# A change to a kernel

A Trainium2 kernel in Tile. Each change is traced through the code before it is run; then its result is given, and at the end why.

## The inputs

From the reference program:

~~~python
D_MODEL = 1024
BATCH = 1
SEQ = 512
DEPTH = 1
N_META = 16
BLOCK = 128
MLA_HEADS = 8
QK_NOPE = 64
QK_ROPE = 32
V_HEAD = 64
Q_LORA = 256
KV_LORA = 128
ROPE_THETA = 10000.0
MLA_WIDTH = MLA_HEADS * V_HEAD
CONV_CH = 512
CONV_K = 31
CONV_WIDTH = CONV_CH
MIX_WIDTH = MLA_WIDTH + CONV_WIDTH
IN_COLS = 2 * CONV_CH + Q_LORA + KV_LORA + QK_ROPE
N_KEYS = 128
N_EXPERTS = N_KEYS * N_KEYS
PEER_HEADS = 8
PEER_DK = 128
PEER_DK_HALF = PEER_DK // 2
PEER_TOPK = 16
PEER_CHUNK = 128
NORM_EPS = 1e-6
DEPTH_2 = 2
N_A_LAYERS = DEPTH_2 // 2
N_B_LAYERS = DEPTH_2 - N_A_LAYERS
CONV_WIDTH_2 = 3
FFN_HIDDEN = -(-8 * D_MODEL // (3 * 256)) * 256
N_HEADS = 16
N_KV_GROUPS = 4
HEADS_PER_GROUP = N_HEADS // N_KV_GROUPS
HEAD_DIM = 64
L_CMP = 32
D_CMP = 16
L_SLC = 64
N_SEL = 16
WINDOW = 512
CMP_HIDDEN = 256
Q_BLOCK = 64
N_KV_SETS = 6
RMS_EPS = 1e-5
NEG_INF = -1e30
FORCE_BONUS = 1e4
_drawn_inputs = setup_inputs
def setup_inputs(seed=0):
    out = dict(first_inputs(seed))
    for name, value in second_inputs(seed + 1).items():
        if name != "x":
            out[name + "_2"] = value
    return out
def setup_inputs(seed=0):
    import zlib
    import numpy as np
    out = dict(_drawn_inputs(seed))
    spreads = {}
    factors = {'g_q': 3.397,
     'b_conv_ln': 3.054,
     'g_out_attn': 3.25,
     'g_out_conv': 3.24,
     'g_ffn_norm': 7.147,
     'kv_norm_2': 8.0,
     'cmp_pe_k_2': 22.827,
     'cmp_pe_v_2': 60.604,
     'b_norm_2': 8.0,
     'f_norm_2': 3.506}
    for name, (base, spread) in spreads.items():
        noise = np.random.default_rng([zlib.crc32(name.encode()), seed]).standard_normal(out[name].shape)
        drawn = base * np.exp(spread * noise) if base else spread * noise
        out[name] = __import__('jax').numpy.asarray(drawn.astype(out[name].dtype))
    for name, factor in factors.items():
        out[name] = (out[name] * factor).astype(out[name].dtype)
    return out
~~~

## The kernel

This version passes the check below. Parts that the changes do not touch are left out, as marked.

~~~python
import math
from contextlib import ExitStack
import numpy as np
import concourse.bass as bass
import concourse.tile as tile
from concourse import mybir
F32 = mybir.dt.float32
F32R = mybir.dt.float32r
F16 = mybir.dt.float16
U32 = mybir.dt.uint32
AF = mybir.ActivationFunctionType
OP = mybir.AluOpType
# ... lines 13 to 47 left out
SUB = 16
GROUPS = ((64, 2), (64, 2))
TD = T - sum(n for n, _ in GROUPS)
NSB = TD // SUB
# ... lines 52 to 84 left out
class Stream:
# ... lines 86 to 91 left out
    def pump(self, load_to, split_to):
        nc = self.nc
        while self.nload < min(load_to + 1, len(self.pieces)):
            src = self.pieces[self.nload]
            n = src.shape[-1]
# ... lines 97 to 100 left out
        while self.nsplit < min(split_to + 1, len(self.pieces)):
# ... lines 102 to 104 left out
            nc.scalar.copy(hi[:, :n], t[:, :n])
# ... lines 106 to 117 left out
    V, S, PE, GP = nc.vector, nc.scalar, nc.tensor, nc.gpsimd
# ... lines 119 to 122 left out
def _body(tc, nc, V, S, PE, GP, A, out, upto, tap, ctx):
    def pool(stack, name, bufs=1, **kw):
# ... lines 125 to 128 left out
    wraw = pool(ctx, "wraw", 3)
# ... lines 130 to 144 left out
        for tag, banks, bufs in PSUM_SETS[kind]:
# ... lines 146 to 217 left out
    def split(hi, lo, src, g):
        if g is None:
            S.copy(hi, src)
            V.tensor_tensor(lo, src, r32(hi), op=OP.subtract)
        else:
            S.activation(hi, src, AF.Copy, scale=g)
# ... lines 224 to 246 left out
    class Norm:
# ... lines 248 to 250 left out
        def add(self, src, g=1.0, eng=None):
            if self.first:
                S.activation(self.acc[:, :self.n], src, AF.Square, scale=g)
# ... lines 254 to 256 left out
            S.activation(sq[:, :self.n], src, AF.Square, scale=g)
# ... lines 258 to 265 left out
        def rows_fin(self, dim, e):
# ... lines 267 to 270 left out
            for m, c in parts:
                S.activation(sd[:m, c], self.ps[:m, c], AF.Sqrt, bias=eps[:m, e:e + 1], scale=1.0 / dim)
# ... lines 273 to 275 left out
        def spread(self, r, name="rq", ps=None, own=None):
# ... lines 277 to 282 left out
            S.copy(rb[:, :T], ps[:, :T])
            if self.n > T:
# ... lines 285 to 287 left out
                S.copy(rb[:, T:], ps[:, :m])
# ... lines 289 to 297 left out
    qa = pool(st0, "qa")
    def zt(i, dtype=F32):
        return qa.tile([128, 2, T], dtype, name=f"z{i}")
# ... lines 301 to 307 left out
    with ExitStack() as st:
        b1 = pool(st, "b1")
        wk = pool(st, "wk", 2)
# ... lines 311 to 342 left out
        def glu_b(pb):
            tb = wk.tile([128, TP], F32, name="tb")
            V.tensor_tensor(h2(tb), halves(pb), h2(rB), op=OP.mult)
            sg = wk.tile([128, TP], F32, name="sg")
            S.activation(sg, tb, AF.Tanh, scale=0.5)
            return sg
        def glu_a(j, sg, pa):
            ta = wk.tile([128, TP], F32, name="tb")
# ... lines 351 to 360 left out
        def conv_a(j, n):
            both = j in CB
            acc = wk.tile([128, T], F32, name="cva", bufs=1) if both else cacc[j]
            for i in range(n):
                w = col("conv_w", 31 * j + i)
                if i == 0:
                    S.activation(acc, cb[:, j, 0:T], AF.Identity, scale=w, bias=0.0 if both else col("conv_b", j))
                else:
                    t = wk.tile([128, T], F32, name="tap", bufs=4)
                    S.activation(t, cb[:, j, i:i + T], AF.Copy, scale=w)
# ... lines 371 to 404 left out
        def conv_norm():
# ... lines 406 to 411 left out
            mu = wk.tile([128, T], F32, name="sg")
            S.activation(mu, ps[:, :T], AF.Copy, scale=1.0 / 512)
# ... lines 414 to 433 left out
            for j in range(4):
                S.activation(cacc[j], cacc[j], AF.Silu, bias=col("b_ln", j), scale=col("g_ln", j))
# ... lines 436 to 465 left out
        V.tensor_tensor(h2(ckv), halves(ps), h2(rB), op=OP.mult)
# ... lines 467 to 476 left out
        krf = wk.tile([64, TP], F32, name="tb")
# ... lines 478 to 483 left out
        kr2 = wk.tile([32, TP], F32, name="sg")
        V.tensor_tensor(kr1, krf[0:32], tab[0:32, 0], op=OP.mult)
        V.tensor_tensor(kr2, krf[32:64], tab[32:64, 1], op=OP.mult)
        V.tensor_tensor(kr1, kr1, kr2, op=OP.add)
# ... lines 488 to 490 left out
        for u in range(2):
            wuq = get()
            for j in range(4):
                ps = gemm(wuq, cqh, cql, 2, j * 256)
                if u == 0:
                    if j % 2 == 0:
                        t1 = wk.tile([128, T], F32, name="tb")
                        V.tensor_tensor(t1, ps, tab[:, 0, M0:], op=OP.mult)
                    else:
                        t2 = wk.tile([128, T], F32, name="sg")
# ... lines 501 to 505 left out
                else:
                    S.activation(qh(2 * j)[0:64], ps[0:64], AF.Copy, scale=-sc)
# ... lines 508 to 515 left out
        for c in range(4):
            ps = gemm_tp(w, 1, kvh, kvl, c * 128)
            S.copy(h2(kh[0:64, 2 * c]), halves(ps)[0:64])
            V.tensor_copy(h2(kh[0:64, 2 * c + 1]), halves(ps)[64:128])
        for b in range(4):
# ... lines 521 to 525 left out
            (V.tensor_copy if b % 2 else S.copy)(vt[b], ps)
        ps = bank()
        PE.matmul(ps[:M0], lhsT=ckv[:, T:], rhs=w[2][:, 512:], start=True, stop=True)
        S.copy(vm, ps[:M0])
# ... lines 530 to 563 left out
        def at_s(h):
# ... lines 565 to 578 left out
            for i in range(4):
# ... lines 580 to 582 left out
                if i < 3:
                    V.tensor_tensor_reduce(x, in0=views[i], in1=tri[:, TP - L:], scale=1.0, scalar=3.0e38,
                                           op0=OP.add, op1=OP.min, accum_out=m0)
                else:
                    V.tensor_tensor_reduce(x[:, :M0], in0=sA[:, 416:432], in1=tri[:, :M0], scale=1.0, scalar=3.0e38,
                                           op0=OP.add, op1=OP.min, accum_out=m0)
                    V.tensor_tensor_reduce(x[:, M0:], in0=sD, in1=tri[:, M0:], scale=1.0, scalar=m0,
                                           op0=OP.add, op1=OP.min, accum_out=m0)
                S.activation(x, x, AF.Exp, bias=sm4[:, 0, i:i + 1], scale=-1.0, accum_out=sm4[:, 1, i:i + 1])
# ... lines 592 to 599 left out
        def at_t(h, b):
# ... lines 601 to 610 left out
            (V.tensor_copy if b in MC else S.copy)(PT[:, TO[b]:TO[b] + n], pt[:, :n])
            if b == 3:
                S.copy(PT[:M0, TO[4]:TO[4] + 128], pt[:M0, n:n + 128])
# ... lines 614 to 676 left out
    with ExitStack() as st:
        with st0 as st1:
            with ExitStack() as st2:
# ... lines 680 to 683 left out
                def product(X, n, rname, step, evac, il, ir):
                    todo, rb, pss = [], None, {}
                    def part(d, ks):
# ... lines 687 to 699 left out
                    part(0, range(il))
                    if ir > 4:
                        part(1, range(ir - 4))
                    n.rows_mm()
                    rr = n.rows_fin(512, 0)
                    part(0, range(il, 4))
                    step()
                    part(1, range(max(ir - 4, 0), SL))
                    rb = n.spread(rr, rname)[:, :T]
                    part(1, range(SL, 4))
                    done(0)
                    done(1)
                    for d in range(2, 8):
                        part(d, range(4))
# ... lines 714 to 720 left out
                def enter_p(d):
                    S.activation(xgh[:, d], H[d], AF.Copy, scale=col("g_ffn", d))
# ... lines 723 to 782 left out
                def scores(h, qT):
# ... lines 784 to 790 left out
                    for i in range(4):
                        S.activation(sS[2 * i + h // 4][:, h % 4].rearrange("p a n -> p (a n)"), ps[:, i * 256:(i + 1) * 256],
                                     AF.Copy, scale=r4[:, i:i + 1])
                def norm_x(k):
# ... lines 795 to 797 left out
                    S.copy(xg[:, k], tn[:, 384:])
                for h in range(8):
# ... lines 800 to 802 left out
                    S.copy(qT, ps)
# ... lines 804 to 825 left out
                for a, (t0, n, P) in enumerate(groups):
                    for b in range(P):
                        (V.tensor_copy if b else S.copy)(xt[a][b * n:b * n + n], ps[t0 - 384:t0 - 384 + n])
            ig = pool(st1, "ig")
            wk = pool(st1, "wk2", 2)
            iop = ig.tile([128, 128, 2], F16, name="iop")
            nc.gpsimd.dma_start(iop, A["iop"])
            dr = pool(ctx, "dr", 1, space=bass.MemoryType.DRAM)
            gd = dr.tile([NSB, 128, 128, SUB], F32, name="gd")
# ... lines 835 to 845 left out
            def pick(eg):
                for a, (t0, n, P) in enumerate(groups):
                    ps = bank()
                    PE.matmul(ps[:, :256], lhsT=dup[:, a], rhs=eg.rearrange("p a n -> p (a n)"), start=True, stop=True)
# ... lines 850 to 870 left out
                loaded = GB - 1
                yield
                for n, (a, v, j) in enumerate(todo):
                    while loaded < min(len(todo), n + gp["la"] + 1):
                        load(*todo[loaded])
                        loaded += 1
                    g = tiles.pop(0)
                    t0, m, P = groups[a]
                    L = 128 // P
                    if not v:
                        V.scalar_tensor_tensor(g, g, 1.0, xt[a], op0=OP.mult, op1=OP.mult,
                                               accum_out=gdt[:, a, j:j + 1])
                        if j == L - 1:
                            S.activation(gdt[:, a, :L], gdt[:, a, :L], AF.Gelu)
                            V.tensor_tensor(gdt[:, a, :L], gdt[:, a, :L], gga[:, a, :L], op=OP.mult)
                    elif j == 0:
                        gac[a] = gx.tile([128, 1024], F32, name="xt", bufs=len(GROUPS))
                        V.tensor_scalar(gac[a], g, gdt[:, a, 0:1], None, op0=OP.mult)
                    else:
                        V.scalar_tensor_tensor(gac[a], g, gdt[:, a, j:j + 1], gac[a], op0=OP.mult, op1=OP.add)
                    yield
                    if v and j == L - 1:
                        ps = bank()
                        for k in range(8):
                            PE.matmul(ps[:, k * m:(k + 1) * m], lhsT=gac[a][:, k * 128:(k + 1) * 128],
                                      rhs=fold[:, a, :m], start=True, stop=True)
                        h = hT[:, :, M0 + t0:M0 + t0 + m]
                        V.tensor_tensor(h, ps[:, :8 * m].rearrange("p (k t) -> p k t", k=8), h, op=OP.add)
            fold = gx.tile([128, len(GROUPS), 64], F32, name="fold")
            for a, (t0, n, P) in enumerate(groups):
                V.tensor_reduce(fold[:, a, :n], ident.rearrange("p (b t) -> p t b", b=P), op=OP.add, axis=AX.X)
            gat, gac = [], {}
            gp = {"pk": None, "la": GB - 1, "n": 0}
            def gstep(n=1):
                for _ in range(n):
                    if gat and next(gat[0], 1):
                        gat.pop(0)
            def route(i):
                yield from first.pop(i) if i in first else rank(i, range(0, 8, 2))
                sv, si, ts, tp = rk.pop(i)
                tpf = tp.rearrange("p h k -> p (h k)")
                ii = wk.tile([128, 8, 128], U32, name="ol")[:, :4]
                V.tensor_scalar(ii[:, 0], tpf, 4, None, op0=OP.logical_shift_right)
                V.tensor_scalar(ii[:, 1], tpf, 15, None, op0=OP.bitwise_and)
                V.tensor_scalar(ii[:, 2], tpf, 2, None, op0=OP.logical_shift_right)
                V.tensor_scalar(ii[:, 3], tpf, 3, None, op0=OP.bitwise_and)
                yield 0.6
                fl = wk.tile([128, 16, 128], F16, name="oh")[:, :5]
                V.tensor_copy(fl[:, 0:4], ii)
                V.tensor_scalar(fl[:, 4], tpf, 64, None, op0=OP.is_ge)
                V.tensor_scalar(fl[:, 2], fl[:, 2], -12.0, None, op0=OP.add)
                V.tensor_tensor(fl[:, 2:4], fl[:, 2:4], fl[:, 0:2], op=OP.subtract)
                V.tensor_tensor(fl[:, 2:4], fl[:, 2:4], fl[:, 4, None].to_broadcast([128, 2, 128]), op=OP.mult)
                V.tensor_tensor(fl[:, 0:2], fl[:, 0:2], fl[:, 2:4], op=OP.add)
                id01 = wk.tile([128, 3, 128], F32, name="id01", bufs=1)
                ge = id01[:, 2].rearrange("p (h k) -> p h k", h=8)
                V.tensor_tensor(ge, ts, ts[:, :, 0:1].to_broadcast([128, 8, 16]), op=OP.subtract)
                yield 2.2
                S.activation(ge, ge, AF.Exp)
                for p in range(2):
                    sif = wk.tile([128, 16, 8, 2], F16, name="sif", bufs=1)
                    S.copy(sif, si[:, :, p].rearrange("p h a -> p a h")[:, :, :, None]
                           .to_broadcast([128, 16, 8, 2]))
                    eq = wk.tile([128, 16, 128], F16, name="o0", bufs=1)
                    V.tensor_tensor(eq.rearrange("p a (n t) -> p a n t", t=2),
                                    fl[:, p].rearrange("p (n t) -> p n t", t=2)[:, None]
                                    .to_broadcast([128, 16, 64, 2]),
                                    iop[:, 0:16, None, :].to_broadcast([128, 16, 64, 2]), op=OP.is_equal)
                    yield 1.3
                    e = eq.rearrange("p a (h k t) -> p (a h) k t", h=8, t=2)
                    V.tensor_tensor(e, e, sif.rearrange("p a h t -> p (a h) t")[:, :, None, :]
                                    .to_broadcast([128, 128, 8, 2]), op=OP.mult)
                    yield 1.7
                    for n in (8, 4, 2):
                        V.tensor_tensor(eq[:, 0:n], eq[:, 0:n], eq[:, n:2 * n], op=OP.add)
                    V.tensor_tensor(id01[:, p], eq[:, 0], eq[:, 1], op=OP.add)
                    yield 2.3
                gs = wk.tile([128, 2, 8], F32, name="gs", bufs=1)
                V.tensor_reduce(gs[:, 0], ge, op=OP.add, axis=AX.X)
                V.reciprocal(gs[:, 1], gs[:, 0])
# ... lines 951 to 957 stand in the diff
                    gat.append(gathered())
                    gstep()
                    if i * 8 >= NSB:
                        return
                pt = bank()
                for p in range(3):
                    PE.transpose(pt[:, p * 128:(p + 1) * 128], id01[:, p], ident)
# ... lines 965 to 975 stand in the diff
                ib = iop[:, None].to_broadcast([128, SUB // 2, 128, 2])
                third = turn[0] % 3 == 2
                turn[0] += 1
# ... lines 979 to 993 stand in the diff
                for q in range(SUB // 8):
                    ps = bank("d").rearrange("p (t i) -> p t i", t=8)
                    for t in range(8):
                        tt = 8 * q + t
                        l = o1[:, tt // 2, :, tt % 2]
                        o = ps[:, t]
                        PE.matmul(o, lhsT=l, rhs=oh[:, tt // 2, :, tt % 2], start=True, stop=False)
                        PE.matmul(o, lhsT=l, rhs=ol[:, tt // 2, :, tt % 2], start=False, stop=True)
# ... lines 1002 to 1015 stand in the diff
            live = True
            for c in ahead:
                a = u_chunk(c, wk)
                nc.scalar.dma_start(ad[c], a)
                budget = min(budget, 0.0) + BUD
                if ahead.index(c) % 6 in GR:
                    gstep()
                    budget -= 1.9
                while live and budget > 0:
                    try:
                        budget -= next(gen)
                    except StopIteration:
                        live = False
            while live:
                try:
                    next(gen)
                except StopIteration:
                    live = False
        psum_set("dense")
        pk = pool(st, "pk")
        vs_ = pool(st, "vs", 3)
        NT = TD // 128
        seq = [c for f0, sp_, f1 in runs for c in sp_ + f0 + f1]
        at = {c: n for n, c in enumerate(seq)}
        vst = Stream(nc, vs_, "vr", vs_, "vh", "vl", [A["vr"][c * 128:c * 128 + 128] for c in seq], 4, 2)
        gt, aw, nw = {}, {}, {}
        PG = 6
        def load_g(r, b, eng):
            if r < len(runs):
                if b == 0:
                    gt[r] = pk.tile([128, NSB, RUN, SUB], F32, name="gt", bufs=2)
                m = NSB // PG
                sl = slice(b * m, b * m + m)
                eng.dma_start(gt[r][:, sl].rearrange("p b i t -> p b (i t)"),
                              gd[sl, :, RUN * r:RUN * (r + 1)].rearrange("b p i t -> p b (i t)"))
        def load_a(c):
            aw[c] = pk.tile([128, TD], F32, name="act", bufs=4)
            nc.sync.dma_start(aw[c], ad[c])
        def w_prod(c):
            a = aw[c]
            V.tensor_tensor(a.rearrange("p (b t) -> p b t", t=SUB), a.rearrange("p (b t) -> p b t", t=SUB),
                            gt[c // RUN][:, :, c % RUN, :], op=OP.mult)
        def w_split(c):
            a = aw.pop(c)
            hi = pk.tile([128, TD], F32R, name="wth", bufs=3)
            lo = pk.tile([128, TD], F32R, name="wtl", bufs=3)
            split(hi, lo, a, None)
            nw[c] = hi, lo
        def u_fresh(c):
            aw[c] = u_chunk(c, pk, 4 + NE, "fct")
            gstep(GU)
        acc = [bank("d") for _ in range(NT)]
        def v_pass(c, w):
            first, last = c == seq[0], c == seq[-1]
            def part(t, i, j):
                for h in range(2):
                    f = slice(h * 512, h * 512 + 512)
                    PE.matmul(acc[t][:, f], lhsT=nw[c][i][:, t * 128:t * 128 + 128], rhs=w[j][:, f],
                              start=first and i + j == 0, stop=last and j == 1)
            if last:
                for t in range(NT):
                    for i, j in ((0, 0), (1, 0), (0, 1)):
                        part(t, i, j)
            else:
                for t in range(NT):
                    part(t, 0, 0)
                    part(t, 1, 0)
                for t in range(NT):
                    part(t, 0, 1)
            nw.pop(c)
        st9 = {}
        def enter(ks):
            if ks[0] == 0:
                st9["n"] = Norm(T), Norm(T)
                st9["x"] = xtile(xp)
                gfa = sm.tile([128, 16], F32, name="gfa", bufs=1)[:, :8]
                V.tensor_tensor(gfa, cols[:, slice(COLS["g_final"][0], COLS["g_final"][0] + 8)],
                                cols[:, slice(COLS["a_norm"][0], COLS["a_norm"][0] + 8)], op=OP.mult)
                st9["g"] = gfa
            for k in ks:
# ... lines 1096 to 1138 left out
        for t in range(NT):
            y = vs_.tile([128, 1024], F32, name="vr")
            S.copy(y[:, :512], acc[t][:, :512])
# ... lines 1142 to 1153 left out
    with ExitStack() as st:
        la = pool(st, "la")
        wk = pool(st, "wk3", 2)
# ... lines 1157 to 1168 left out
        for j in range(8):
            ps = prod()
            if R is None:
# ... lines 1172 to 1177 left out
                S.activation(t[:, 1], t[:, 0], AF.Sqrt, bias=eps[:, 1:2], scale=1.0 / D)
# ... lines 1179 to 1186 left out
            cc = wk.tile([128, T], F32, name="cc")
            V.tensor_tensor(cc, ps, R2, op=OP.mult)
            ps = prod()
            cv = wk.tile([128, T + 2], F32, name="cv")
            V.memset(cv[:, 0:2], 0.0)
            V.tensor_tensor(cv[:, 2:], ps, cc, op=OP.mult)
            u = wk.tile([128, T], F32, name="u")
# ... lines 1194 to 1198 left out
            y = wk.tile([128, T], F32, name="cc")
# ... lines 1200 to 1212 left out
    def ffn(xh, xl, nrm, after, ends=None):
        with ExitStack() as st:
            fp = pool(st, "fp")
            wk = pool(st, "wkf", 2)
# ... lines 1217 to 1219 left out
            for f in range(NF):
# ... lines 1221 to 1225 left out
                t = wk.tile([128, T], F32, name="ft")
# ... lines 1227 to 1229 left out
                a = wk.tile([128, T], F32, name="fa")
                V.tensor_tensor(a, pu, t, op=OP.mult)
                split(ah[:, f], al[:, f], a, None)
            for d in range(8):
                if d == 7 and ends is not None:
                    pss = [bank() for _ in range(2)]
                    w = [ws.get()]
                    def part(z, fs):
# ... lines 1238 to 1240 left out
                    for z in range(2):
                        part(z, range(8))
                    w += [ws.get(), ws.get()]
                    part(0, range(8, NF))
                    e = [ends(z, pss[z]) for z in range(2)]
                    next(e[0])
                    part(1, range(8, 8 + FE[0]))
                    next(e[0])
                    part(1, range(8 + FE[0], 8 + FE[1]))
                    next(e[0])
                    part(1, range(8 + FE[1], NF))
# ... lines 1252 to 1273 left out
    with ExitStack() as stB:
# ... lines 1275 to 1293 left out
        def cmp_s(g, x):
# ... lines 1295 to 1308 left out
            S.activation(xf, xf, AF.Exp, scale=-1.0)
# ... lines 1310 to 1318 left out
        def cmp_b(g, xf):
# ... lines 1320 to 1322 left out
            S.copy(PTc[:, g], pt)
        qs, bt = {}, {}
        def head(h):
# ... lines 1326 to 1328 left out
            (GP.tensor_copy if QG else S.copy)(q[hi0:hi0 + 64], src)
# ... lines 1330 to 1334 left out
        with ExitStack() as stC:
            with ExitStack() as stD:
# ... lines 1337 to 1351 left out
                for f in range(8):
# ... lines 1353 to 1359 left out
                    for a in range(2):
# ... lines 1361 to 1368 left out
                        else:
                            sg = 4 * ((f - 4) // 2) + 2 * (f % 2) + a
                            for u in range(2):
                                S.copy(kst[0][64 * u:64 * u + 64, sg], kf[gs])
# ... lines 1373 to 1387 left out
                for i in range(4):
                    S.activation(vt[:, i], pv[i // 2][:, (i % 2) * 512:(i % 2) * 512 + 512], AF.Copy,
                                 scale=r4[:, i:i + 1])
# ... lines 1391 to 1413 left out
                for u in range(2):
                    S.copy(kbc[64 * u:64 * u + 64, :, 32 * u:32 * u + 31],
                           ps[:64, :124].rearrange("p (g n) -> p g n", g=4))
                for h in range(4):
                    S.copy(vbd[32 * h:32 * h + 31, :, 64 * h:64 * h + 64],
                           ps[:31, 512:768].rearrange("p (g n) -> p g n", g=4))
            hp = pool(stB, "hp", 2)
            with ExitStack() as stD:
# ... lines 1422 to 1426 left out
                for f in range(8):
                    ps = gemm(ws.get(), bh, bl)
                    V.scalar_tensor_tensor(qf[:, f], ps, -0.125, rB[:, :T], op0=OP.mult, op1=OP.mult)
                    if f == 0:
# ... lines 1431 to 1433 left out
                        S.copy(gt.rearrange("p i c -> p (i c)"), ps[:, :192])
# ... lines 1435 to 1443 left out
        with ExitStack() as stC:
# ... lines 1445 to 1455 left out
            def at_s(u):
# ... lines 1457 to 1462 left out
                for i in range(4):
# ... lines 1464 to 1477 left out
                    for e in ((0, 1) if i == 1 else (i,)):
# ... lines 1479 to 1481 left out
                        V.tensor_tensor_reduce(y, in0=ps[e][:, :L], in1=bt[h][:, 512 - L:], scale=1.0, scalar=3.0e38,
                                               op0=OP.add, op1=OP.min, accum_out=sm4[:, 0, e:e + 1])
                        S.activation(x, y, AF.Exp, bias=sm4[:, 0, e:e + 1], scale=-1.0,
# ... lines 1485 to 1495 left out
            def at_t(u, b):
# ... lines 1497 to 1503 left out
                if b == 2 and len(PT) == 4:
                    for j in (2, 3):
                        o, n = TO[j] - TO[2], 512 - 128 * j
                        S.copy(PT[j][:, :n], pt[:, o:o + n])
                else:
                    (V.tensor_copy if (b, u % 4) in DC else S.copy)(PT[b][:, :c], pt[:, :c])
            def at_o(u, js):
# ... lines 1511 to 1522 left out
                if js[-1] == 3 and s:
                    S.copy(yh[:, c], ob[c])
                    late.append(c)
            n, late = 32, []
            xc = sm.tile([128, TP], F32, name="rq", bufs=1)[:, :512].rearrange("p (a n) -> p a n", n=32)
            c3 = cmp_s(3, xc)
            for k in range(n + 4):
# ... lines 1530 to 1534 left out
                for b in range(3):
# ... lines 1536 to 1542 left out
                    if b == 1 and late:
                        c = late.pop()
                        V.tensor_tensor(yl[:, c], ob.pop(c), r32(yh[:, c]), op=OP.subtract)
                next(soft, None)
            for c in late:
# ... lines 1548 to 1559 left out
    def after1(d):
# ... lines 1561 to 1564 left out
        S.activation(H[d], H[d], AF.Copy, scale=col("final_norm", d))
    outd = out.rearrange("(d p) t -> p d t", p=128)
    def ends(z, ps):
# ... lines 1568 to 1573 left out
        S.activation(h, h, AF.Copy, scale=col("final_norm", 7))
# ... lines 1575 to 1581 left out
        S.activation(r[:, 0], pr[:, :2], AF.Sqrt, bias=eps[:, 1:2], scale=1.0 / D)
# ... lines 1583 to 1590 left out
        S.copy(rb, pb[:, :256])
# ... lines 1592 to 1599 left out
def prep(I):
    f = np.float32
    I = {k: np.asarray(v) for k, v in I.items()}
    A = {}
    def ft(w):
        K, F = w.shape
# ... lines 1606 to 1704 left out
def kernel(**inputs):
    import concourse.bacc as _bacc
    from concourse.bass_utils import run_bass_kernel_spmd as _run
    arrays = prep(inputs)
    nc = _bacc.Bacc("TRN2", target_bir_lowering=False, num_devices=1)
    aps = {n: nc.dram_tensor(f"in_{n}", a.shape, mybir.dt.from_np(a.dtype), kind="ExternalInput").ap()
# ... lines 1711 to 1716 left out
~~~

## The check

Each version is built for the chip and then run in the instruction-level simulator with its race detector on. The run must end, and the outputs must be finite and agree with the reference within bounds. A version can fail by a data race, a semaphore race, a deadlock, NaN or inf, wrong values, a read of memory that it has not written, or a refusal by the build. The simulator fills memory that was never written with NaN and refuses most reads of bytes that still belong to an earlier tile. Tile gives a tile its slot at its first write; tiles of one tag take their slots in the order in which the code first writes them, while other ready work may be reordered; a deadlock over slots is found when the kernel is built.

## Change 1, to the kernel above

~~~diff
--- before.py
+++ after.py
@@ -951,7 +951,7 @@
                 V.tensor_tensor(ge, ge, gs[:, 1, :, None].to_broadcast([128, 8, 16]), op=OP.mult)
                 yield BUD
                 if i == 3:
-                    eg = wk.tile([128, 2, 128], F32, name="eg", bufs=1)
+                    eg = wk.tile([128, 8, 128], F32, name="o1")[:, :2]
                     V.scalar_tensor_tensor(eg[:, 0], id01[:, 0], 128.0, id01[:, 1], op0=OP.mult, op1=OP.add)
                     V.tensor_copy(eg[:, 1], id01[:, 2])
                     pick(eg)
@@ -965,11 +965,18 @@
                 tk = wk.tile([128, 4, 128], F16, name="tk")
                 S.copy(tk[:, 0:2].rearrange("p a n -> p (a n)"), pt[:, 0:256])
                 S.activation(tk[:, 2], pt[:, 256:384], AF.Copy, scale=2048.0)
+                tg = wk.tile([128, 128], F32, name="tg")
+                S.copy(tg, tk[:, 2])
                 V.scalar_tensor_tensor(tk[:, 3], pt[:, 256:384], 2048.0, tk[:, 2], op0=OP.mult, op1=OP.subtract)
                 yield 0.3
-                return tk
+                return tk, tg
             turn = [0]
-            def onehots(tk, s):
+            def gate_high(tg, s, o0, oh, part):
+                for t in range(part * SUB // 2, (part + 1) * SUB // 2):
+                    S.activation(oh[:, t // 2, :, t % 2], o0[:, t // 2, :, t % 2], AF.Copy,
+                                 scale=tg[:, s * SUB + t:s * SUB + t + 1])
+            def onehots(tk, s, before):
+                tk, tg = tk
                 def bc(r):
                     return tk[:, r, s * SUB:(s + 1) * SUB].rearrange("p (b t) -> p b t", t=2)[:, :, None, :] \
                         .to_broadcast([128, SUB // 2, 128, 2])
@@ -979,15 +986,18 @@
                 shape = [128, SUB // 2, 128, 2]
                 o1, oh, ol = (qa.tile(shape, F16, name=z) if third else wk.tile(shape, F16, name=o)
                               for o, z in (("o1", "z6"), ("oh", "z7"), ("ol", "z0")))
-                o0 = wk.tile(shape, F16, name="o0", bufs=1)
+                o0 = qa.tile(shape, F16, name="z1") if turn[0] % 2 else wk.tile(shape, F16, name="o0", bufs=1)
                 V.tensor_tensor(o1, ib, bc(1), op=OP.is_equal)
+                for x in before[-1:]:
+                    gate_high(*x, 0)
                 yield 1.3
                 V.tensor_tensor(o0, ib, bc(0), op=OP.is_equal)
                 yield 1.8
-                V.tensor_tensor(oh, o0, bc(2), op=OP.mult)
-                yield 1.8
+                for x in before[-1:]:
+                    gate_high(*x, 1)
                 V.tensor_tensor(ol, o0, bc(3), op=OP.mult)
                 yield 1.8
+                before[:] = [(tg, s, o0, oh)]
                 return o1, oh, ol
             def build_g(i, s, o1, oh, ol):
                 stg = wk.tile([128, 128, SUB], F32, name="stg")
@@ -1002,14 +1012,18 @@
                     S.activation(stg[:, :, 8 * q:8 * q + 8], ps.rearrange("p t i -> p i t"), AF.Copy, scale=1.0 / 2048.0)
                 nc.scalar.dma_start(gd[i * 8 + s], stg)
             def routing():
-                late = []
+                late, before = [], []
                 for i in (3, 0, 1, 2):
                     tk = yield from route(i)
                     for s in range(min(8, NSB - 8 * i)):
-                        a = yield from onehots(tk, s)
+                        a = yield from onehots(tk, s, before)
                         late.append((i, s) + a)
                         if len(late) > 1:
                             build_g(*late.pop(0))
+                    for x in before:
+                        for part in range(2):
+                            gate_high(*x, part)
+                    before[:] = []
                 for a in late:
                     build_g(*a)
             gen, budget = routing(), 0.0
~~~

### Trace

1. The hunks in order.
   - `eg` moves from its own tag (`bufs=1`, `[128, 2, 128]` F32) to the first two rows of a `[128, 8, 128]` F32 tile of tag `o1`.
   - `route` adds `tg`, an F32 `[128, 128]` copy of `tk[:, 2]`, and returns the pair `tk, tg`.
   - `gate_high` is new: eight ScalarE scaled copies per part, filling `oh` from `o0`.
   - `onehots` takes `before`. `o0` alternates between `qa` tag `z1` and `wk` tag `o0`. The VectorE product for `oh` goes, and the previous subchunk's `oh` is filled instead.
   - `routing` carries `before` and flushes it after each `i`.

2. Sizes. From `TD = T - sum(...)`, TD is 512 − 128 = 384 and NSB is 24. Tag `o1` holds `[128, 8, 128, 2]` F16, 8·128·2·2 = 4096 bytes per partition; `eg`'s backing tile is 8·128·4 = 4096, so the tag does not grow. The old `eg` tag gives back 2·128·4 = 1024 bytes, and `tg` with the pool's two buffers costs 2·512 = 1024. `z1` is `[128, 2, T]` F32, 4096 bytes with T = 512, the same as the F16 shape put there. The net growth is zero.

3. `eg` in tag `o1`: can it take a slot from a one-hot that is still live? Routing runs `(3, 0, 1, 2)`, so `route(3)` writes `eg` before any `onehots`. `pick(eg)` is called at once and its matmul reads `eg`. The rest of `pick` is left out, but it is a plain call made before any one-hot. The following `o1` tiles take the other slot or wait for `pick`'s reads. `eg[:, 0]` and `eg[:, 1]` are both written before the slice is read; rows 2 to 7 are never read. Closed.

4. Return value at `i == 3`. `if i * 8 >= NSB: return` gives 24 >= 24, so `tk` is None, and `range(min(8, 0))` is empty. `tk, tg = tk` is never run on None, and the flush loops over an empty list. For i = 0, 1, 2 there are eight trips each.

5. Values. The old product was `o0` times `bc(2)`, where `bc` lays column `s * SUB + 2b + t` on index (b, ·, t). In `gate_high`, t goes 0 to 7 for part 0 and 8 to 15 for part 1, since `part * SUB // 2` is 0 then 8. It writes `oh[:, t // 2, :, t % 2]` with scale `tg[:, s * SUB + t]`, the same element. `tg` is the F16-rounded value widened to F32, so one times it rounds back to F16 exactly, and `tk[:, 3]` is still the residual against that value. `s` is carried in the tuple, so s = 7 reads columns 112 to 127, the last of 128.

6. Legality. The scale is a `[128, 1]` F32 operand in SBUF. The Trainium skill's page on ScalarE activation LUTs allows per-partition pointer operands for scale. Input and output are SBUF F16 with a step of two elements; F16 is 2-byte aligned, and the output is not PSUM. `S.copy(tg, ...)` precedes the reads on the same engine, and Tile tracks that dependency.

7. Is `oh` complete before `build_g` reads it? Trip 0: `before` is empty, `late` has one entry, nothing is built. Trip 1: `gate_high` parts 0 and 1 fill `oh` of trip 0, then `late` has two and trip 0 is built. Middle trip 4: trip 3's `oh` is filled, then trip 3 is built. After trip 7 of an `i`, the flush fills trip 7's `oh` with both parts; it is built after the next group's first `onehots`, or in the final `for a in late`. `before[:] = []` prevents a second fill. All 16 t columns are written before each matmul.

8. Lifetime of `o0`. `turn[0] += 1` comes first, so trips 0, 2, 4 see an odd count and use `z1`; trips 1, 3, 5 use `wk` `o0`. At trip 1, `o0` of trip 0 is in `z1`, read by part 0, then `wk` `o0` is written, then part 1 reads `z1`. Two live tiles, two places. Trip 2's write to `z1` comes in the code after trip 1 finished reading it. `route(i + 1)` writes `eq` into `wk` `o0` with `bufs=1`; trip 7 of i = 0 has turn 8, so its `o0` lies there, but the flush reads it before `route(1)` starts. The slot frees.

9. Late first write of `oh`: does it change slot order? First writes of tag `oh` are now trip 0 during trip 1, trip 1 during trip 2, and so on, still in ascending order. With `third`, trips 2, 5, 8 use `z7` and refill three trips later, after the earlier build. `route`'s `fl` shares tag `oh`; the flush writes the last `oh` before `fl` is written. With two slots, the pending `oh` and `fl` fit, as `fl` is only read inside `route`. In ScalarE's strict FIFO, `gate_high` waits on VectorE work and on a slot freed by earlier builds, all of them earlier in the code. No cycle appears.

10. `z1` of `qa`, `bufs=1`: is another tile still live there? The lines that define the occupants are left out. The scores go to `sS[2 * i + h // 4]`, each `[128, 4, ...]` with 256 columns per head, 4096 bytes, eight tiles in all, which would match z0 to z7. If so, z6 and z7 belong to i = 3 and z0, z1 to i = 0, and all four are done once `route(0)` has ranked, before the first `onehots`. The passing use of z6, z7 and z0 only fits that picture; it is not proof. No printed line reads a `z1` tile after this point.

11. `tg` has two buffers, and each group's `tg` is last read in its own flush, so the third group waits on nothing later. ScalarE reads `o0` while VectorE reads it for `ol`: two SBUF reads, no conflict.

12. Weighing. No printed line leads to a fault. The riskiest new access is the write of `o0` into `z1`, whose earlier holder is unseen; the alternation on `turn[0] % 2` closes its reuse by later trips. The forecast is that the version builds and gives the same values.

Verdict before the run: it passes the check (chance of passing: 83 in 100).

### Result

The version passed the check. It also gave the right result on a Trainium2 chip.

## Why change 1 passed

A near version deadlocked:

~~~text
DeadlockException: Deadlock detected!
Tile o0_5213 (needed by I-5214, InstTensorTensor from kernel.py::935) is waiting for a slot of tag 'o0' (without tag= or offset=, a tile's tag is its name) of pool 'wk2' (bufs=1); all of that tag's slots are held by o0_4606.
Tile wr_5340 (needed by I-5341, InstDMACopy from kernel.py::98) is waiting for a slot of tag 'wr' (without tag= or offset=, a tile's tag is its name) of pool 'wraw' (bufs=3); all of that tag's slots are held by wr_5216, wr_5258, wr_5301.
[cut]
~~~

From that version to this one:

~~~diff
--- before.py
+++ after.py
@@ -1021,7 +1021,8 @@
                         if len(late) > 1:
                             build_g(*late.pop(0))
-                for x in before:
-                    for part in range(2):
-                        gate_high(*x, part)
+                    for x in before:
+                        for part in range(2):
+                            gate_high(*x, part)
+                    before[:] = []
                 for a in late:
                     build_g(*a)
~~~

The riskiest place is tag `o0` of `wk2`, with `bufs=1`. `route` writes `eq` there, and every one-hot that sees an even `turn[0]` keeps its `o0` there. The eighth one-hot of i = 0 sees `turn[0]` at 8, so its `o0` is in that slot, and ScalarE must read it in `gate_high`.

The version that passed runs `gate_high(*x, part)` and `before[:] = []` inside `for i`. The last reads are thus in the code before the next `route` first writes `eq`.

The near version had the flush after the `for i` loop. The last one-hot of i = 0 was then last read in the first `onehots` of i = 1, behind the whole of `route(1)`. The message fits: `o0_5213`, needed by an `InstTensorTensor` at `kernel.py::935`, which counts back to the `is_equal` into `eq`, waits while `o0_4606` holds the only slot. Likely `o0_4606` is that last one-hot, and the `wr` wait is a consequence; the message is cut and names no reader.

The deciding rule, that a slot frees only after all of a tile's accessors, comes from Tile's notes; the message shows the wait. The chip run gave the right result.

The trace in hindsight. Step 8 decided it: it placed the eighth one-hot (turn 8) in `wk` `o0`, named `eq` as the next writer, and closed the matter with the flush before `route(1)`. That is the line the near version lacked. The counts hold: NSB = 384/16 = 24, 4096 bytes for `o1` and `z1`, 1024 given back against 1024 added, and `z7` on trips 2, 5, 8. Step 10 rests on left-out lines and a guess about which tiles occupy `z1`; the pass settles that the slot was free in this build, though not who held it. Step 9's forecast of no cycle is settled too.

To carry over. When a read of a `bufs=1` tile is deferred to a later trip, check that after the last trip a flush reads it before the code writes the next tile of that tag, here `eq` in `route`.
